# A change to a kernel

A Trainium2 kernel in raw Bass. Each change is traced through the code before it is run; then its result is given, and at the end why.

## The inputs

From the reference program:

~~~python
D_MODEL = 1024
BATCH = 1
SEQ = 256
DEPTH = 2
N_GROUPS = 4
GROUP_W = D_MODEL // N_GROUPS
EPS = 1e-6
MLSTM_HEADS = 4
MLSTM_DH = GROUP_W // MLSTM_HEADS
MLSTM_CONV = 4
MLSTM_CHUNK = 64
MLA_HEADS = 4
MLA_NOPE = 64
MLA_ROPE = 32
MLA_V = GROUP_W // MLA_HEADS
MLA_Q_RANK = 192
MLA_KV_RANK = 128
ROPE_BASE = 10000.0
Q_BLOCK = 128
GLA_HEADS = 4
GLA_DK = GROUP_W // (2 * GLA_HEADS)
GLA_DV = GROUP_W // GLA_HEADS
GLA_GATE_RANK = 16
GLA_TAU = 16.0
GLA_CHUNK = 64
CONV_CH = GROUP_W
CONV_WIDTH = 31
D_FF = 256 * ((8 * D_MODEL // 3 + 255) // 256)
N_EXPERTS = 8
TOP_K = 2
MOE_BLOCK = 256
N_DENSE = (DEPTH + 1) // 2
N_MOE = DEPTH // 2
IN_SPLITS = (
    2 * MLSTM_HEADS * MLSTM_DH,
    MLSTM_HEADS * MLSTM_DH,
    MLSTM_HEADS * MLSTM_DH,
    2 * MLSTM_HEADS,
    MLA_Q_RANK,
    MLA_KV_RANK,
    MLA_ROPE,
    GLA_HEADS * GLA_DK,
    GLA_HEADS * GLA_DK,
    GLA_HEADS * GLA_DV,
    GLA_HEADS * GLA_DV,
    GLA_GATE_RANK,
    2 * CONV_CH,
)
~~~

The reference program's inputs, by name, type and shape:

~~~text
x: float32 [1, 256, 1024]
positions: int32 [1, 256]
norm1_g: float32 [2, 1024]
w_in: float32 [2, 1024, 2680]
mlstm_conv_w: float32 [2, 4, 512]
mlstm_conv_b: float32 [2, 512]
mlstm_gate_b: float32 [2, 8]
mla_q_norm_g: float32 [2, 192]
mla_w_uq: float32 [2, 192, 384]
mla_kv_norm_g: float32 [2, 128]
mla_w_ukv: float32 [2, 128, 512]
gla_w_alpha: float32 [2, 16, 128]
gla_b_alpha: float32 [2, 128]
conv_w: float32 [2, 31, 256]
conv_b: float32 [2, 256]
conv_ln_g: float32 [2, 256]
conv_ln_b: float32 [2, 256]
fuse_g: float32 [2, 1024]
w_out: float32 [2, 1024, 1024]
norm2_g: float32 [2, 1024]
ffn_w_gate: float32 [1, 1024, 2816]
ffn_w_up: float32 [1, 1024, 2816]
ffn_w_down: float32 [1, 2816, 1024]
moe_router: float32 [1, 1024, 8]
moe_w_gate: float32 [1, 8, 1024, 2816]
moe_w_up: float32 [1, 8, 1024, 2816]
moe_w_down: float32 [1, 8, 2816, 1024]
final_norm_g: float32 [1024]
~~~

## The kernel

This version passes the check below. Parts that the changes do not touch are left out, as marked.

~~~python
import math
from contextlib import ExitStack
import numpy as np
import concourse.bass as bass
from concourse import mybir
F32 = mybir.dt.float32
F32R = mybir.dt.float32r
I32 = mybir.dt.int32
U32 = mybir.dt.uint32
ALU = mybir.AluOpType
ACT = mybir.ActivationFunctionType
AX_X = mybir.AxisListType.X
LN_EXP = "natural_log_exp_and_others"
P = 128
# ... lines 15 to 18 left out
SPLIT = 3
# ... lines 20 to 34 left out
N_IN = len(IN_ORDER)
# ... lines 36 to 44 left out
N_OUT = 4
# ... lines 46 to 88 left out
    at = RING_PLACE[v]
# ... lines 90 to 98 left out
    def done(self, ins):
        self.n += 1
        ins.then_inc(self.sem, 1)
    def wait(self, lag=0):
        if self.n > lag:
            self.eng.wait_ge(self.sem, self.n - lag)
def build(nc, x, positions, norm1_g, w_in, mlstm_conv_w, mlstm_conv_b, mlstm_gate_b,
# ... lines 106 to 109 left out
    DEPTH, D, _ = w_in.shape
    S = x.shape[1]
    TT = S // P
    KD = D // P
# ... lines 114 to 116 left out
    E = moe_w_gate.shape[1]
# ... lines 118 to 121 left out
    LAYER_PIECES = [0, N_IN + N_OUT + N_FFN]
    MOE0 = LAYER_PIECES[1] + N_IN + N_OUT
# ... lines 124 to 126 left out
    def sb(name, shape, dt=F32, where=ctx):
        return where.enter_context(nc.sbuf_tensor(name, shape, dt))
    with ctx:
# ... lines 130 to 160 left out
        ident = sb("ident", [P, P])
# ... lines 162 to 181 left out
        before = sb("before", [P, P])
# ... lines 183 to 186 left out
        with ExitStack() as part:
            sel = sb("sel", [P, TT, P], F32, part)
            selT = sb("selT", [P, TT, P], F32, part)
        ctx.enter_context(nc.sbuf_tensor("keep_ln", [P, 2, 256], F32))
        router = sb("router", [P, KD, E])
# ... lines 192 to 211 left out
        rstd = sb("rstd", [P, TT, 4])
# ... lines 213 to 252 left out
        with ExitStack() as part:
# ... lines 254 to 268 left out
            ident_r = sb("ident_r", [P, P], F32R, part)
            mask_kr = sb("mask_kr", [P, P], F32R, part)
# ... lines 271 to 277 stand in the diff
            sg = sb("sg", [P, TT, WIDE], F32, part)
            hid = sb("hid", [P, TT, WIDE], F32, part)
# ... lines 280 to 282 left out
            zeros = sb("zeros", [P, D], F32, part)
        with ExitStack() as part:
            rank_slot = sb("rank_slot", [P, PIECE], F32, part)
            raw_slots = sb("raw_slots", [P, 2, PIECE], F32, part)
            with ExitStack() as norms:
                norm_sq = sb("norm_sq", [P, D], F32, norms)
            fin_g = sb("fin_g", [P, D], F32, part)
            size_f = 4 * (1024 + 1024 + 4096 + 1024 - 96)
        ctx.enter_context(nc.sbuf_tensor("keep_b", [P, max(size_b, size_f) // 4 + 96], F32))
        with ExitStack() as part:
            with ExitStack() as rows:
                yrows = sb("yrows", [P, D], F32, rows)
                xrows = sb("xrows", [P, D], F32, rows)
            u32 = sb("u32", [P, KD, S], F32, part)
            spare = sb("spare", [P, KD, S], F32, part)
# ... lines 298 to 303 stand in the diff
            keys = sb("keys", [P, TT, JOBS + 1], F32, part)
            wts = sb("wts", [P, TT, JOBS], F32, part)
# ... lines 306 to 316 left out
            jobs_f = sb("jobs_f", [P, OVER + 1], F32, part)
            jobs_i = sb("jobs_i", [P, OVER + 1], I32, part)
# ... lines 319 to 324 stand in the diff
        with ExitStack() as part:
            low_raw = sb("low_raw", [P, SPLIT, PIECE], F32, part)
        low = sb("low", [P, SPLIT, PIECE], F32R)
        tokens_d = nc.dram_tensor("token_rows", [S, D], F32, kind="Internal").ap()
        tokens_q = tokens_d.rearrange("r (q d) -> (r q) d", q=4)
        xrows_q = xrows[:, :].rearrange("p (j d) -> p j d", j=4)
        ones_at = [part[:, 768:1024].rearrange("p (t n) -> p t n", t=TT) for part in (yrows, xrows)]
# ... lines 332 to 343 stand in the diff
        OUT_BANKS = (3, 6, 7, 5)
        SCATTER_BANKS = (0, 1, 2, 3)
# ... lines 346 to 352 left out
        DENSE_ACC = ((2, 3), (5, 6))
        ACC_BANKS = (5, 6)
# ... lines 355 to 361 stand in the diff
        sems = {}
        for name in (
                "x0_in", "x1_in", "ident_ready", "pos_in", "stage_zero", "norm1_in", "rows_in", "gateb_in", "ln_in", "moe_in", "ukv_in",
                "consts", "cols_tr", "cols_ready", "ang_ready", "b_half",
                "high_ready", "low_ready", "piece_used",
                "h_ready", "rstd_ready", "un_ready", "norm_tr", "uth_ready", "utl_ready",
# ... lines 368 to 374 left out
                "p_tr", "pT_ready", "pv_ready", "y_a", "ga_ready", "gs_ready", "go_ready",
# ... lines 376 to 382 stand in the diff
                "scat_ready", "added", "scaled_ready", "row_ready", "tokens_written", "places_ready", "ones_ready", "rows_added", "out_ready", "end_moved",
# ... lines 384 to 389 left out
        moe_slots = [ring[:, v, :] for v in MOE_SLOTS] + [low_raw[:, i, :] for i in range(SPLIT)] + [raw_slots[:, i, :] for i in range(2)] + [un_slot[:, :], rank_slot[:, :]]
        moe_loaded, moe_slots = in_place(moe_loaded), in_place(moe_slots)
        def bc(ap, shape):
            return ap.to_broadcast(shape)
# ... lines 394 to 502 left out
        def _(sp):
            def load(n, dst_src):
                if BEFORE_OF[n] is not None:
                    sp.wait_ge(s["low_ready"], BEFORE_OF[n] + 1)
                assert len(dst_src) == 2
                for dst, src in dst_src:
                    sp.dma_start(dst, src).then_inc(loaded[SLOT_OF[n]], 16)
# ... lines 510 to 529 left out
            def load_ffn(n0, l, wg, wu, wd):
                for i, (kind, c) in enumerate(FFN_ORDER):
                    n = n0 + i
                    if i == EARLY:
                        sp.wait_ge(*mixers_done(l))
# ... lines 535 to 550 left out
            for t in range(TT):
                sp.dma_start(h[:, t, :], x[0, t * P:(t + 1) * P, :]).then_inc(s[f"x{t}_in"], 16)
            for p in range(N_IN):
                if p == 4:
                    sp.wait_ge(s["rows_in"], 16 * 11)
# ... lines 556 to 563 left out
            def expert(e, j):
# ... lines 565 to 567 left out
                for p, (kind, i) in enumerate(MOE_ORDER):
                    g = N_FFN * j + p
                    if not isinstance(j, int):
                        if p >= RING:
                            sp.wait_ge(s["piece_used"], used_of(j, p - RING))
                    elif g >= DEEP:
                        sp.wait_ge(s["piece_used"], MOE0 + g - DEEP + 1)
                    elif RING_PLACE[g] < RING:
                        for freed, count in SLOT_FREED.get(MOE_SLOTS[RING_PLACE[g]], ()):
                            sp.wait_ge(s[freed], count)
                        sp.wait_ge(s["low_ready"], BEFORE_OF[MOE0 + RING_PLACE[g]] + 1)
                    elif RING_PLACE[g] < RING + SPLIT:
                        sp.wait_ge(s["piece_used"], MOE0 - SPLIT + RING_PLACE[g] - RING + 1)
                    elif RING_PLACE[g] < RING + SPLIT + 2:
                        sp.wait_ge(*mixers_done(1))
# ... lines 583 to 588 stand in the diff
                        src = wd[256 * i:256 * i + 256, :].rearrange("(p s) n -> p (s n)", s=2)
                    else:
                        src = (wu if kind == "u" else wg)[:, 0, PIECE * i:PIECE * i + PIECE]
                    if isinstance(j, int) and g == N_JOBS * N_FFN - 1:
                        sp.dma_start(dst[:, 0:D], src[:, 0:D]).then_inc(moe_loaded[place_of(j, p)], 16)
                        sp.dma_start(dst[:, D:2 * D], src[:, D:2 * D]).then_inc(s["end_moved"], 16)
                    else:
                        sp.dma_start(dst, src).then_inc(moe_loaded[place_of(j, p)], 16)
# ... lines 597 to 604 stand in the diff
            sp.wait_ge(s["jobs_ready"], 2)
            n_over = sp.value_load(jobs_i[0:1, OVER:OVER + 1], min_val=0, max_val=OVER)
            with sp.If(n_over > 0):
                with sp.Fori(E, n_over + E) as j:
                    sp.wait_ge(s["piece_used"], used_of(j - 1, N_FFN - 1))
                    expert(sp.value_load(jobs_i[0:1, bass.ds(j - E, 1)], min_val=0, max_val=E - 1), j)
            sp.wait_ge(s["out_ready"], 2)
            sp.dma_start(out[0, 0:P, :], h[:, 0, :]).then_inc(s["end_moved"], 16)
            sp.wait_ge(s["out_ready"], 3)
            sp.dma_start(out[0, P:2 * P, 512:D], h[:, 1, 512:D]).then_inc(s["end_moved"], 16)
            sp.wait_ge(s["end_moved"], 16 * 4)
        @block.gpsimd
        def _(pool):
# ... lines 618 to 644 left out
            rows = lambda i, n: stage[i:i + n, 0, :]
# ... lines 646 to 658 left out
            for l in range(DEPTH):
                pool.dma_start(gate_b[:, l, :], bc(mlstm_gate_b[l:l + 1, :], [P, 8])).then_inc(s["gateb_in"], 16)
# ... lines 661 to 690 left out
            for l in range(DEPTH):
# ... lines 692 to 728 left out
                if l == 0:
                    pool.dma_start(router[:, :, :], moe_router[0].rearrange("(k p) e -> p k e", p=P)).then_inc(s["moe_in"], 16)
# ... lines 731 to 733 left out
                for i, src in enumerate((conv_ln_g, conv_ln_b)):
                    pool.dma_start(ln_gb[:, i, :], bc(src[l:l + 1, :], [P, 256])).then_inc(s["ln_in"], 16)
# ... lines 736 to 779 left out
                if l == 0:
# ... lines 781 to 783 left out
                    pool.dma_start(slots_d.rearrange("(p e) c -> p (e c)", e=E), zeros[:, :]).then_inc(s["tokens_in"], 16)
            pool.wait_ge(*mixers_done(1))
            for j in range(E):
# ... lines 787 to 797 stand in the diff
            for k, w in enumerate((w1, w2)):
                chain.done(pool.tensor_copy(pairs[:, :, k, 0], w[:, :]))
                chain.done(pool.tensor_copy(pairs[:, :, k, 2], tokcode[:, :]))
            chain.wait()
            for t in range(TT):
# ... lines 803 to 818 stand in the diff
            chain.done(pool.tensor_copy(pair_slot[0:64, 1, :], table[0:64, :, 0]))
            chain.wait()
            for r in range(3):
                for q in range(4):
                    chain.done(pool.tensor_copy(by_part[32 * q:32 * q + 32, r, :, :], by_slot[32 * r:32 * r + 32, :, :]))
# ... lines 824 to 833 left out
            def gather_rows(n):
                if n > 1:
                    pool.wait_ge(s["xT_tr"], n - 1)
                else:
                    pool.wait_ge(s["first_T"], 2)
                chain.done(pool.memset(xrows_q[:, 0:chunks_of(n), :], 0.0))
                chain.wait()
                for r in range(chunks_of(n)):
                    pool.indirect_dma_start(xrows_q[:, r, :], None, tokens_q[:, :], bass.IndirectOffsetOnAxis(quad_idx[:, r, n:n + 1], 0),
                                            bounds_check=4 * S - 1, oob_is_err=False).then_inc(s["tokens_in"], 16)
# ... lines 844 to 846 left out
        def _(act):
            chain = Chain(act, s["act_chain"])
            def split_high(n, width=PIECE):
                act.wait_ge(loaded[SLOT_OF[n]], 32 * FILL_OF[n])
                if n >= SPLIT:
                    act.wait_ge(s["piece_used"], n - SPLIT + 1)
                act.activation(high[:, n % SPLIT, 0:width], slot(n)[:, 0:width], ACT.Copy).then_inc(s["high_ready"], 1)
            def tile_rstd(t, k=None, squares=un, halves=False):
                if halves:
                    for i in range(2):
                        act.wait_ge(s["h_ready"], 4 * k + 2 * t + i + 1)
# ... lines 858 to 862 left out
                else:
                    if k is not None:
                        act.wait_ge(s["h_ready"], 4 * k + 2 * t + 2)
# ... lines 866 to 870 left out
                act.activation(rstd[:, t, 0:1], lnv[:, t, 0:1], ACT.Exp, scale=-0.5).then_inc(s["rstd_ready"], 1)
# ... lines 872 to 875 left out
            def tile_gains(k, first, t, banks, steps=range(4)):
                for g in steps:
                    act.wait_ge(s["norm_tr"], steps_before(k) + 4 * t + g + 1)
                    for i in range(2):
                        kd = 2 * g + i
# ... lines 881 to 883 left out
            def gains_of(k, first, at, g, b):
                act.wait_ge(s["norm_tr"], steps_before(k) + at + 1)
                for i in range(2):
                    kd = 2 * g + i
# ... lines 888 to 905 left out
            def ffn(n0, start):
# ... lines 907 to 911 left out
                for c in range(CHUNKS):
# ... lines 913 to 915 left out
                    act.wait_ge(s["piece_used"], n0 + at + 1)
# ... lines 917 to 928 left out
            for l in range(DEPTH):
# ... lines 930 to 932 left out
                def used(name):
                    act.wait_ge(s["piece_used"], n0 + IN_AT[name] + 1)
                def tiles2(name, w):
                    return bank[Z_BANK[name]][:, 0:TT * w].rearrange("p (t n) -> p t n", t=TT)
                if l:
# ... lines 938 to 945 left out
                    act.wait_ge(s["piece_used"], n - SPLIT + 1)
                    act.activation(high[:, n % SPLIT, 0:PIECE // 2], slot(n)[:, 0:PIECE // 2], ACT.Copy).then_inc(s["b_half"], 1)
                    tile_gains(3 * l, NORM1 + KD * l, 1, START_BANKS[l])
                    act.activation(high[:, n % SPLIT, PIECE // 2:], slot(n)[:, PIECE // 2:], ACT.Copy).then_inc(s["high_ready"], 1)
# ... lines 950 to 970 left out
                else:
                    act.wait_ge(s["tokens_in"], ZEROED)
# ... lines 973 to 1135 left out
                if l == 0:
# ... lines 1137 to 1140 left out
                    tile_gains(3 * l + 2, NORM2 + KD * l, 1, SPLIT_BANKS)
                    for t in range(TT):
                        tile_rstd(t, 0)
                    act.preload_act_table(ACT.Silu)
                    act.wait_ge(s["rstd_ready"], 4)
                    ffn(DENSE0, start=3)
            def u32_out(t):
                act.wait_ge(s["norm_tr"], steps_before(5) + 2 * t + 1)
                act.activation(u32[:, 0:4, t * P:(t + 1) * P], bank[ROUTE_BANKS[t][0]][:, :].rearrange("p (k n) -> p k n", k=4),
                               ACT.Copy).then_inc(s["u32_act"], 1)
            act.wait_ge(s["utl_ready"], steps_before(5))
# ... lines 1152 to 1174 stand in the diff
            last.then_inc(s["egap_ready"], 1)
            act.preload_act_table(ACT.Silu)
            def results(n):
# ... lines 1178 to 1181 left out
                act.wait_ge(s["piece_used"], N_FFN * n + MOE0)
                if j in HALF_JOBS:
                    for i in range(2):
                        at = slice(i * 256, (i + 1) * 256)
# ... lines 1186 to 1189 left out
            def silu_bank(j, b, last):
                if b < last:
                    act.wait_ge(s["bank_done"], ends_before(j) + (b + 1))
                else:
                    act.wait_ge(s["piece_used"], used_of(j, SEGS - 1))
# ... lines 1195 to 1210 left out
            def x_out(x, n):
                for k in range(4):
                    last = act.activation(x[:, k, 0:n], bank[5][:, k * n:(k + 1) * n], ACT.Copy, scale=gains[:, k:k + 1])
                last.then_inc(s["x_act"], 1)
# ... lines 1215 to 1225 left out
            def half(j, kind="plain"):
                if kind == "over":
# ... lines 1228 to 1230 left out
                    for t in range(TT):
                        act.dma_start(over_x[:, t, :], tokens_d.rearrange("(t p) d -> t p d", t=TT)[t, :, :]).then_inc(moe_loaded[DEEP - 2], 16)
# ... lines 1233 to 1247 left out
            def finish(n):
                act.preload_act_table_set(LN_EXP)
                act.wait_ge(s["piece_used"], N_FFN * n + MOE0)
                act.activation(yrows[0:64, 0:512], bank[ACC_BANKS[0]][0:64, :], ACT.Copy, scale=wslot[0:64, :]).then_inc(s["yh_ready"], 1)
# ... lines 1252 to 1257 stand in the diff
                act.wait_ge(s["added"], 4 * n_jobs - (4 * E - 1 - i))
                at = slice(half * 512, (half + 1) * 512)
                chain.done(act.activation(squares[:, t, at], h[:, t, at], ACT.Square, accum_out=ss[:, t, half:half + 1]))
                chain.wait()
                if half == 0:
                    chain.done(act.activation(ss[:, t, 0:1], ss[:, t, 0:1], ACT.Copy, scale=1.0 / D, bias=EPS))
                else:
                    chain.done(act.activation(lnv[:, t, 0:1], ss[:, t, 1:2], ACT.Ln, bias=ss[:, t, 0:1], scale=1.0 / D))
                    chain.wait()
                    act.activation(rstd[:, t, 0:1], lnv[:, t, 0:1], ACT.Exp, scale=-0.5).then_inc(s["rstd_ready"], 1)
            act.wait_ge(s["rstd_ready"], 10)
# ... lines 1269 to 1273 left out
        def _(dve):
            chain = Chain(dve, s["dve_chain"])
            def split_low(n, width=PIECE):
                dve.wait_ge(s["high_ready"], n + 1)
                to = low[:, n % SPLIT, :]
                dve.tensor_tensor(to[:, 0:width], slot(n)[:, 0:width],
                                  high[:, n % SPLIT, 0:width].bitcast(F32), ALU.subtract).then_inc(s["low_ready"], 1)
            def normalize(l, t):
                dve.wait_ge(s["rstd_ready"], 4 * l + t + 1)
                for i in range(2):
                    at = slice(i * 512, (i + 1) * 512)
                    dve.tensor_scalar(un[:, t, at], h[:, t, at], rstd[:, t, 0:1], None, ALU.mult).then_inc(s["un_ready"], 1)
            def tile_gains(k, first, t, banks, steps=range(4)):
                for g in steps:
                    dve.wait_ge(s["uth_ready"], steps_before(k) + 4 * t + g + 1)
                    for i in range(2):
                        kd = 2 * g + i
# ... lines 1291 to 1295 left out
            def gains_of(k, first, at, g, b):
                dve.wait_ge(s["uth_ready"], steps_before(k) + at + 1)
                for i in range(2):
                    kd = 2 * g + i
# ... lines 1300 to 1303 left out
            def ffn(n0, scale, start):
# ... lines 1305 to 1309 left out
                for c in range(CHUNKS):
# ... lines 1311 to 1325 left out
                    last.then_inc(s["hTl_ready"], 1)
            def add_half(t, half, b, sem, value):
                dve.wait_ge(s[sem], value)
                dst = h[:, t, half * 512:(half + 1) * 512]
                dve.tensor_tensor(dst, bank[b][:, :], dst, ALU.add).then_inc(s["h_ready"], 1)
# ... lines 1331 to 1334 left out
            for l in range(DEPTH):
# ... lines 1336 to 1338 left out
                def used(name):
                    dve.wait_ge(s["piece_used"], n0 + IN_AT[name] + 1)
# ... lines 1341 to 1345 left out
                    add_tile(1, DENSE_ACC[1], "piece_used", DENSE0 + N_FFN)
# ... lines 1347 to 1360 left out
                if l:
                    dve.wait_ge(s["moe_in"], 16)
                    dve.tensor_tensor(router[:, :, :], router[:, :, :], bc(cols[:, 0, NORM2 + KD:NORM2 + 2 * KD].unsqueeze(2), [P, KD, E]),
                                      ALU.mult).then_inc(s["router_ready"], 1)
                if l == 0:
                    split_in("l1")
                if l:
# ... lines 1368 to 1371 left out
                    dve.tensor_tensor(low[:, n % SPLIT, PIECE // 2:], slot(n)[:, PIECE // 2:],
                                      high[:, n % SPLIT, PIECE // 2:].bitcast(F32), ALU.subtract).then_inc(s["low_ready"], 1)
# ... lines 1374 to 1411 left out
                dve.tensor_tensor(gb[:, :, :], zl[:, :, 0:8], bc(gate_b[:, l:l + 1, :], [P, TT, 8]), ALU.add).then_inc(s["gates_in"], 1)
# ... lines 1413 to 1468 left out
                dve.tensor_tensor(y[:, :, 256:512].rearrange("p t (h n) -> p t h n", h=HEADS),
                                  bank[7][:, :].rearrange("p (t h n) -> p t h n", t=TT, h=HEADS),
                                  bc(psums[:, :, :].unsqueeze(3), [P, TT, HEADS, DH]), ALU.mult).then_inc(s["y_a"], 1)
# ... lines 1472 to 1540 left out
                if l == 0:
                    add_tile(*out_tiles[0])
                    tile_gains(3 * l + 2, NORM2 + KD * l, 0, SPLIT_BANKS)
# ... lines 1544 to 1546 left out
                    tile_gains(3 * l + 2, NORM2 + KD * l, 1, SPLIT_BANKS)
                    dve.wait_ge(s["rstd_ready"], 4)
                    ffn(DENSE0, rstd, 2)
                else:
                    add_tile(*out_tiles[0])
            def u32_out(t):
# ... lines 1553 to 1564 stand in the diff
                chain.wait()
                chain.done(dve.tensor_copy(idf[:, t, :], idx8[:, t, :]))
                chain.wait()
                chain.done(dve.tensor_tensor(oh[:, t, :, :], bc(iota[:, 0:E].unsqueeze(1), [P, 2, E]),
                                             bc(idf[:, t, 0:2].unsqueeze(2), [P, 2, E]), ALU.is_equal))
                chain.wait()
# ... lines 1571 to 1581 stand in the diff
            chain.done(dve.scalar_tensor_tensor(out=rank1[:, :, :], in0=bank[2][:, 0:TT * E].rearrange("p (t e) -> p t e", t=TT), scalar=1.0,
                                                in1=routed[:, :, :].bitcast(F32), op0=ALU.add, op1=ALU.mult))
# ... lines 1584 to 1586 left out
            dve.wait_ge(s["rstd_ready"], 6 + TT)
            for t in range(TT):
                last = dve.tensor_scalar(slots_of(sel[:, t, 0:96]), ranks_of(iota[:, 0:96]), keys[:, t, 0:1], rstd[:, t, 0:1], ALU.is_equal, ALU.mult)
# ... lines 1590 to 1592 left out
            def route_weights():
                dve.wait_ge(s["over_ready"], 1)
                dve.wait_ge(s["egap_ready"], 1)
# ... lines 1596 to 1711 left out
            def tokens_turned(n):
                dve.wait_ge(s["tokens_in"], 16 * before_of(n + 1, chunks_of) - 16 * chunks_of(0) + SLOTTED)
                if n > 1:
                    dve.wait_ge(s["piece_used"], used_of(n - 2, 2 * SEGS - 1))
# ... lines 1716 to 1719 left out
                dve.tensor_tensor(x, x, bc(gains[:, :].unsqueeze(2), [P, KD, 32 * r]), ALU.mult).then_inc(s["xT_tr"], 1)
            def x_out(x, n):
                dve.tensor_tensor(x[:, 4:8, 0:n], bank[6][:, 0:4 * n].rearrange("p (k n) -> p k n", k=4),
                                  bc(gains[:, 4:8].unsqueeze(2), [P, 4, n]), ALU.mult).then_inc(s["x_dve"], 1)
            def gated(j, b, last):
# ... lines 1725 to 1727 left out
                else:
                    dve.wait_ge(s["piece_used"], used_of(j, 2 * SEGS - 1))
# ... lines 1730 to 1733 left out
            def finish(n):
                dve.wait_ge(s["selT_ready"], n - (E - 1))
                dve.wait_ge(s["piece_used"], N_FFN * n + MOE0)
# ... lines 1737 to 1742 left out
            def slot_tokens(j):
# ... lines 1744 to 1748 left out
                for ones_, token in zip(ones_at, tokens):
                    for t in range(TT):
# ... lines 1751 to 1757 stand in the diff
                        at = slice(n_half * 512, n_half * 512 + 512)
                        last = dve.tensor_tensor(h[:, t, at], bank[SCATTER_BANKS[2 * t + n_half]][:, :], h[:, t, at], ALU.add)
# ... lines 1760 to 1786 left out
            dve.wait_ge(s["first_T"], 2)
# ... lines 1788 to 1804 left out
            dve.wait_ge(s["fin_in"], 16)
            dve.wait_ge(s["added"], 4 * n_jobs - (4 * E - 3))
            dve.tensor_tensor(scaled[:, :], h[:, 1, 0:512], fin_g[:, 0:512], ALU.mult).then_inc(s["scaled_ready"], 1)
            dve.wait_ge(s["added"], 4 * n_jobs - (4 * E - 4))
            for t, half in ((0, 0), (0, 1), (1, 1)):
                at = slice(half * 512, (half + 1) * 512)
                dve.wait_ge(s["rstd_ready"], 8 + t + 1)
# ... lines 1812 to 1814 left out
        def _(pe):
            owner = {}
            def claim(b, sem, value):
                if b in owner:
                    pe.wait_ge(*owner[b])
                owner[b] = (s[sem], value)
# ... lines 1821 to 1849 left out
            def ffn(n0, first_half, last_half):
                def products(kind, c, ts=range(TT)):
# ... lines 1852 to 1854 left out
                    for t in ts:
# ... lines 1856 to 1858 left out
                        for k in range(4):
                            kd = 4 * kh + k
# ... lines 1861 to 1865 left out
                    if TT - 1 in ts:
                        last.then_inc(s["piece_used"], 1)
                def down(c, half_of, ts=range(TT), fs=(0, 1)):
                    n = n0 + FFN_AT[(f"d{half_of}", c)]
                    pe.wait_ge(s["hTl_ready"], c + 1)
# ... lines 1871 to 1881 left out
                    if 1 in fs and TT - 1 in ts:
                        last.then_inc(s["piece_used"], 1)
# ... lines 1884 to 1903 left out
                for c in range(1, CHUNKS):
                    if c < LAST:
# ... lines 1906 to 1911 left out
                        pe.wait_ge(s["hTl_ready"], c)
# ... lines 1913 to 1934 left out
            pe.transpose(bank[7][:, 0:P], stage[:, 2, :], ident[:, :]).then_inc(s["cols_tr"], 1)
            for l in range(DEPTH):
# ... lines 1937 to 1945 left out
                def half(name, i, reader=None, ahead_of_last=None):
# ... lines 1947 to 1972 left out
                    if i == 1:
                        last.then_inc(s["piece_used"], 1)
# ... lines 1975 to 1977 left out
                def decays(pair):
# ... lines 1979 to 1985 left out
                    for hd in pair:
                        pe.matmul(bank[D_BANKS[hd]][:, :].rearrange("p (a n) -> p a n", a=2)[:, :, 0:P], ident_r[:, :],
                                  bc(mask_kr[:, :].unsqueeze(1), [P, 2, P]), start=False, stop=True).then_inc(s["x_ready"], 1)
# ... lines 1989 to 2028 left out
                def out_half(at, t, halves=(0, 1)):
# ... lines 2030 to 2042 left out
                    elif t == 1:
                        last.then_inc(s["piece_used"], 1)
# ... lines 2045 to 2052 left out
                if l == 0:
# ... lines 2054 to 2056 left out
                    pe.transpose(bank[4][:, P:2 * P], stage[:, 1, :], ident[:, :]).then_inc(s["cols_tr"], 1)
# ... lines 2058 to 2079 left out
                pe.transpose(bank[6][:, S + P:2 * S], zl[:, 1, 72:200], ident[:, :]).then_inc(s["cq_tr"], 1)
# ... lines 2081 to 2204 left out
                    tile_transposes(2, 0, h, "h_ready", 0, SPLIT_BANKS)
                    out_half(3, 1)
                    ffn(DENSE0,
                        first_half=lambda: tile_transposes(2, 1, h, "h_ready", 0, SPLIT_BANKS),
                        last_half=lambda: tile_transposes(3, 0, un, "un_ready", 4, START_BANKS[1]))
                else:
                    def spin(n):
                        pe.wait_ge(s["route_consts"], 1)
                        pe.wait_ge(*owner[0])
                        for _ in range(n):
                            pe.matmul(bank[0][:, :].rearrange("p (a n) -> p a n", a=4), before_r[:, :],
                                      bc(ones_r[:, :].unsqueeze(1), [P, 4, P]), start=True, stop=True)
                    def route_transposes(t):
                        for i, b in enumerate(ROUTE_BANKS[t]):
                            pe.wait_ge(s["h_ready"], 8 + 2 * t + i + 1)
                            claim(b, ("u32_act", "u32_dve")[i], t + 1)
                            for k in range(4):
                                last = pe.transpose(bank[b][:, k * P:(k + 1) * P], h[:, t, (4 * i + k) * P:(4 * i + k + 1) * P], ident[:, :])
# ... lines 2223 to 2250 stand in the diff
            pe.matmul(bank[2][:, 0:E], before_r[:, :], routed[:, 0, :], start=True, stop=True)
            spin(4)
            pe.matmul(bank[2][:, E:2 * E], ones_r[:, :], routed[:, 0, :], start=True, stop=False)
            pe.wait_ge(s["routed_ready"], 2)
            pe.matmul(bank[2][:, E:2 * E], before_r[:, :], routed[:, 1, :], start=False, stop=True).then_inc(s["rank_ready"], 1)
            claim(4, "over_ready", 1)
            for t in range(TT):
                last = pe.matmul(bank[4][:, 0:E], ones_r[:, :], routed[:, t, :], start=(t == 0), stop=(t == TT - 1))
# ... lines 2259 to 2272 stand in the diff
                pe.wait_ge(s["sel_ready"], n - (E - 3))
                pe.wait_ge(moe_loaded[DEEP - 2], 32 * n + (landed_before(DEEP - 2, N_JOBS * N_FFN) - 32 * (E - 1)))
                for half in range(2):
                    for t in range(TT):
                        last = pe.matmul(bank[5 + half][:, :], sel[:, t, :], over_x[:, t, half * 512:(half + 1) * 512],
                                         start=(t == 0), stop=(t == TT - 1))
                last.then_inc(s["gath_ready"], 1)
            def gathered_transposes(n):
                pe.wait_ge(s["xs_ready"], 2 * n - 2 * (E - 1))
                for kd in range(KD):
                    last = pe.transpose(bank[5 + kd // 4][:, (kd % 4) * P:(kd % 4 + 1) * P], xs[:, kd, :], ident[:, :])
                last.then_inc(s["xT_tr"], 1)
            def finish(n):
# ... lines 2286 to 2289 left out
                for t, n_half in LAST_ORDER:
                    rows = slice(64 * n_half, 64 * n_half + 64)
                    o = bank[SCATTER_BANKS[2 * t + n_half]][:, :]
                    pe.matmul(o, selT[rows, t, :], yrows[rows, 0:512], start=True, stop=True).then_inc(s["scat_ready"], 1)
            def rows_to_tokens(j, turn):
# ... lines 2295 to 2300 left out
                if turns_of(j) == 1:
                    for t in range(TT):
                        for n in range(2):
                            rows = slice(64 * n, 64 * n + 64)
                            last = pe.matmul(out_(t, n)[:, :], ones_at[0][rows, t, :], yrows[rows, 0:512], start=True, stop=True)
                elif turn < 2:
                    for r in range(2):
                        for n in range(2):
                            t, rows = r ^ turn, slice(64 * r + 32 * n, 64 * r + 32 * n + 32)
                            last = pe.matmul(out_(t, n)[:, :], ones_at[0][rows, t, :], yrows[rows, 0:512], start=turn == 0, stop=False)
                else:
                    for q in range(4):
                        t, rows = (q + turn) % 2, slice(32 * q, 32 * q + 32)
# ... lines 2314 to 2328 left out
            def gates(j, kind, whole):
# ... lines 2330 to 2335 left out
                for n, (k, f, wide, sg) in enumerate(runs):
# ... lines 2337 to 2341 left out
                    if kind == "g" and k == 4 and sg == 0 and isinstance(j, int) and j == 0:
                        pe.wait_ge(s["x_dve"], 1)
# ... lines 2344 to 2352 left out
                    if n + 1 == len(runs) or runs[n + 1][1] // 8 > f // 8:
                        last.then_inc(s["piece_used"], 1)
# ... lines 2355 to 2361 left out
            def down(j, i, whole, waited, in_two=False):
# ... lines 2363 to 2384 left out
                last.then_inc(s["piece_used"], 1)
            def big(j):
                if j:
                    pe.wait_ge(s["xT_tr"], j)
                else:
                    pe.wait_ge(s["x_act"], 1)
# ... lines 2391 to 2403 left out
            def half(j, kind="plain"):
                if kind == "over":
# ... lines 2406 to 2409 left out
                    pe.wait_ge(s["x_act"], j - (E - 2))
                    pe.wait_ge(s["x_dve"], j - (E - 2))
# ... lines 2412 to 2448 left out
~~~

## The check

Each version is built for the chip and then run in the instruction-level simulator with its race detector on. The run must end, and the outputs must be finite and agree with the reference within bounds. A version can fail by a data race, a semaphore race, a deadlock, NaN or inf, wrong values, a read of memory that it has not written, or a refusal by the build. The simulator fills memory that was never written with NaN and refuses most reads of bytes that still belong to an earlier tile.

## Change 1, to the kernel above

~~~diff
--- before.py
+++ after.py
@@ -271,7 +271,7 @@
             mask_qr = sb("mask_qr", [P, P], F32R, part)
             size_b = 4 * (40 + 2048 + 2 * S + 4 * S + 2 * 260 + 400 + 352 + S + 2 * S + 512 + 512 + 3 * P)
         with ExitStack() as part:
-            logitsT = sb("logitsT", [E, TT, P], F32, part)
+            sb("pad_before", [P, S], F32, part)
             before_r = sb("before_r", [P, P], F32R, part)
             ones_r = sb("ones_r", [P, P], F32R, part)
         with ExitStack() as part:
@@ -298,6 +298,9 @@
         uTh = sb("uTh", [P, KD, S], F32R)
         uTl = sb("uTl", [P, KD, S], F32R)
         with ExitStack() as part:
+            with ExitStack() as rows:
+                turned = sb("turned", [P, TT, KD, P], F32, rows)
+                scaled_rows = sb("scaled_rows", [P, TT, D], F32, rows)
             scaled = sb("scaled", [P, 512], F32, part)
             act_out = sb("act_out", [P, 16 * P + 64], F32, part)
             hidT = sb("hidT", [P, 17, P], F32, part)
@@ -319,6 +322,7 @@
             by_slot = sb("by_slot", [P, 3, E], F32, part)
             by_part = sb("by_part", [P, 3, 3, E], F32, part)
             quad_idx = sb("quad_idx", [P, 3, E], U32, part)
+            table = sb("table", [P, E, 4], F32, part)
             pair_slot = sb("pair_slot", [P, 2, E], F32, part)
             pair_part = sb("pair_part", [P, 2, E], F32, part)
         high = sb("high", [P, SPLIT, PIECE], F32R)
@@ -332,12 +336,12 @@
         SLOT_ROW = P
         slots_d = nc.dram_tensor("slot_rows", [P * E, SLOT_ROW], F32, kind="Internal").ap()
         ZEROED = 16
-        SLOTTED = 272
+        SLOTTED = 288
         bank = [ctx.enter_context(nc.psum_tensor(f"bank{i}", [P, 512], F32)) for i in range(8)]
         NORM_BANKS = (0, 1, 4, 7)
         Z_BANK = {"b": 0, "a": 5, "mq": 5, "mk": 0, "gqk": 4}
         PAIR_BANKS = {"l": (2, 1), "rg": (6, 5), "vo": (0, 3)}
-        ROUTE_BANKS, LOGITS_BANKS, LOGITT_BANKS = ((0, 1), (4, 2)), (0, 1), (3, 6)
+        ROUTE_BANKS, LOGITS_BANKS = ((0, 1), (4, 2)), (3, 6)
         FUSE_ORDER = (1, 3, 0, 2)
         FUSE_DONE = ("y_a", "y_c", "y_m", "y_g")
         FUSE_BANKS = (5, 4, 0, 0)
@@ -355,7 +359,6 @@
         OWN_BANK = 7
         JOB_AT = (0, 1, 4, 5, 2, 6, 7, 3)
         xs = u32[:, :, P:2 * P]
-        table = u32[:, :, P:2 * P]
         xT = spare[:, :, P:2 * P]
         by_quad = xs.rearrange("p (b k) (q c) -> p q b k c", b=2, q=4)
         pairs = spare[:, 0:4, P:2 * P].rearrange("p (t k) c -> p t k c", t=TT)
@@ -376,7 +379,7 @@
                 "osq_ready", "gss_ready", "grd_ready", "y_g", "conf_tr", "bn_ready", "conf_rstd",
                 "conf_n", "conf_ln", "conf_sig", "y_c", "out_half",
                                 "silu_ready", "hid_ready", "hid_tr", "hTh_ready",
-                "hTl_ready", "logit_ready", "router_ready", "route_consts", "logit_mm", "lt_ready", "first_T", "x_act", "x_dve", "egap_ready", "routed_ready",
+                "hTl_ready", "router_ready", "route_consts", "logit_mm", "turned_ready", "first_T", "x_act", "x_dve", "egap_ready", "routed_ready",
                 "rank_ready", "jobs_ready", "key_copied", "u32_act", "u32_dve", "over_ready", "group_ready", "xs_ready", "tokens_in", "xT_tr", "sel_ready", "selT_tr", "wcol_ready",
                 "bank_done", "fin_in",
                 "gath_ready", "selT_ready", "yh_ready", "yl_ready",
@@ -583,6 +586,8 @@
                     elif RING_PLACE[g] < RING + SPLIT + 3:
                         sp.wait_ge(s["p_tr"], 3 * DEPTH)
                     else:
+                        sp.wait_ge(s["rstd_ready"], 8)
+                        sp.dma_start(fin_g[:, :], bc(final_norm_g.rearrange("(a d) -> a d", a=1), [P, D])).then_inc(s["fin_in"], 16)
                         sp.wait_ge(s["first_T"], 1)
                     dst = moe_slot(j, p)
                     if kind == "d":
@@ -597,8 +602,6 @@
             def expert_of(j):
                 return sp.value_load(order_i[0:1, j:j + 1], min_val=0, max_val=E - 1)
             expert(0, 0)
-            sp.wait_ge(s["rstd_ready"], 8)
-            sp.dma_start(fin_g[:, :], bc(final_norm_g.rearrange("(a d) -> a d", a=1), [P, D])).then_inc(s["fin_in"], 16)
             sp.wait_ge(s["jobs_ready"], 1)
             for j in range(1, E):
                 expert(expert_of(j), j)
@@ -787,11 +790,20 @@
                 pool.memset(job_at[:, j:j + 1], float(JOB_AT[j]))
                 last = pool.memset(job_cap[:, j:j + 1], 32.0 * chunks_of(j))
             last.then_inc(s["consts"], 1)
+            pool.wait_ge(s["h_ready"], 10)
+            pool.wait_ge(s["rstd_ready"], 7)
+            pool.wait_ge(s["piece_used"], MOE0 - SPLIT + 2)
+            for half in range(2):
+                at = slice(512 * half, 512 * half + 512)
+                chain.done(pool.tensor_scalar(scaled_rows[:, 0, at].rearrange("p (q k c) -> p q k c", q=2, k=KD),
+                                              h[:, 0, at].rearrange("p (q c k) -> p q k c", q=2, k=KD), rstd[:, 0, 0:1], None, ALU.mult))
+            chain.wait()
+            pool.dma_start(tokens_d.rearrange("(t p) d -> t p d", t=TT)[0, :, :], scaled_rows[:, 0, :]).then_inc(s["tokens_in"], 16)
             for q in range(4):
                 chain.done(pool.memset(quarter[32 * q:32 * q + 32, :], float(q)))
                 chain.wait()
-            pool.wait_ge(s["tokens_in"], ZEROED)
-            pool.wait_ge(s["tokens_written"], 16 * TT)
+            pool.wait_ge(s["tokens_in"], ZEROED + 16)
+            pool.wait_ge(s["tokens_written"], 16)
             chain.done(pool.memset(pairs[:, :, :, :], 0.0))
             chain.wait()
             pool.wait_ge(s["places_ready"], 1)
@@ -803,16 +815,16 @@
                 for k in range(2):
                     pool.indirect_dma_start(slots_d[:, :], bass.IndirectOffsetOnAxis(place[:, t, k:k + 1], 0), pairs[:, t, k, :], None,
                                             bounds_check=P * E - 1, oob_is_err=False).then_inc(s["tokens_in"], 16)
-            pool.wait_ge(s["tokens_in"], ZEROED + 16 * 2 * TT)
+            pool.wait_ge(s["tokens_in"], ZEROED + 16 + 16 * 2 * TT)
             by_rank = slots_d.rearrange("(r b a e) c -> r a b e c", r=4, b=8, a=4)
             for r in range(3):
                 for a in range(4):
                     at = 32 * r + 8 * a
-                    pool.dma_start(table[at:at + 8, :, 0:4], by_rank[r, a, :, :, 0:4]).then_inc(s["tokens_in"], 16)
+                    pool.dma_start(table[at:at + 8, :, :], by_rank[r, a, :, :, 0:4]).then_inc(s["tokens_in"], 16)
             pool.wait_ge(s["tokens_in"], SLOTTED)
-            chain.done(pool.tensor_scalar(by_slot[:, 0, :], table[:, :, 2], -4.0, float(4 * S), ALU.mult, ALU.add))
-            chain.done(pool.tensor_scalar(by_slot[:, 1, :], table[:, :, 2], -1.0, float(S), ALU.mult, ALU.add))
-            chain.done(pool.tensor_copy(by_slot[:, 2, :], table[:, :, 0]))
+            chain.done(pool.tensor_scalar(by_slot[0:96, 0, :], table[0:96, :, 2], -4.0, float(4 * S), ALU.mult, ALU.add))
+            chain.done(pool.tensor_scalar(by_slot[0:96, 1, :], table[0:96, :, 2], -1.0, float(S), ALU.mult, ALU.add))
+            chain.done(pool.tensor_copy(by_slot[0:96, 2, :], table[0:96, :, 0]))
             chain.done(pool.tensor_scalar(twin_t[0:64, :], table[0:64, :, 2], -1.0, float(S), ALU.mult, ALU.add))
             chain.done(pool.tensor_copy(twin_w[0:64, :], table[0:64, :, 0]))
             chain.done(pool.tensor_scalar(pair_slot[0:64, 0, :], table[0:64, :, 2], -1.0, float(S), ALU.mult, ALU.add))
@@ -1152,23 +1164,19 @@
             act.activation(before_r[:, :], before[:, :], ACT.Copy)
             act.activation(ones_r[:, :], ones[:, 0:P], ACT.Copy).then_inc(s["route_consts"], 1)
             tile_rstd(0, 2, norm_sq[:, :])
+            def turn_half(t, half):
+                act.wait_ge(s["h_ready"], 8 + 2 * t + half + 1)
+                at = slice(64 * half, 64 * half + 64)
+                act.activation(turned[:, t, :, at], h[:, t, 512 * half:512 * half + 512].rearrange("p (n k) -> p k n", k=KD),
+                               ACT.Copy).then_inc(s["turned_ready"], 1)
             u32_out(0)
+            act.wait_ge(s["piece_used"], MOE0 - SPLIT + 1)
+            for half in range(2):
+                turn_half(0, half)
+            turn_half(1, 0)
             u32_out(1)
+            turn_half(1, 1)
             tile_rstd(1, 2, norm_sq[:, :])
-            by_row = tokens_d.rearrange("(t p) (b c) -> t p b c", t=TT, c=P)
-            for t, turned in enumerate((xT, table)):
-                act.wait_ge(s["h_ready"], 8 + 2 * t + 2)
-                act.wait_ge(s["rstd_ready"], 6 + t + 1)
-                if t == 0:
-                    act.wait_ge(s["piece_used"], MOE0)
-                else:
-                    act.wait_ge(s["logit_mm"], TT)
-                quads = turned.rearrange("p (q b) (k c) -> p b q k c", b=2, c=32)
-                feats = h[:, t, :].rearrange("p (q c b k) -> p b q k c", q=4, c=32, b=2)
-                for b in range(2):
-                    chain.done(act.activation(quads[:, b], feats[:, b], ACT.Copy, scale=rstd[:, t, 0:1]))
-                chain.wait()
-                act.dma_start(by_row[t, :, :, :], turned).then_inc(s["tokens_written"], 16)
             act.wait_ge(s["over_ready"], 1)
             for t in range(TT):
                 last = act.activation(egap[:, t:t + 1], gap[:, t:t + 1], ACT.Exp, scale=rstd[:, t, 0:1])
@@ -1252,6 +1260,14 @@
             act.wait_ge(s["first_T"], 1)
             act.wait_ge(s["moe_in"], 32)
             x_out(x_of(0), 96)
+            act.wait_ge(s["first_T"], 2)
+            act.activation(scaled_rows[:, 1, :].rearrange("p (q k c) -> p q k c", q=4, k=KD),
+                           turned[:, 1, :, :].rearrange("p k (q c) -> p q k c", q=4), ACT.Copy, scale=rstd[:, 1, 0:1]).then_inc(s["turned_ready"], 1)
+            act.wait_ge(s["turned_ready"], 5)
+            act.dma_start(tokens_d.rearrange("(t p) d -> t p d", t=TT)[1, :, :], scaled_rows[:, 1, :]).then_inc(s["tokens_written"], 16)
+            act.preload_act_table(ACT.Silu)
+            act.wait_ge(s["tokens_written"], 16)
+            act.wait_ge(s["tokens_in"], ZEROED + 16)
             n_jobs = jobs(act, big, half, finish)
             squares = spare[:, :, :].rearrange("p (t k) n -> p t (k n)", t=TT)
             for i, (t, half) in enumerate(LAST_ORDER):
@@ -1553,12 +1569,9 @@
                 dve.wait_ge(s["norm_tr"], steps_before(5) + 2 * t + 2)
                 dve.tensor_copy(u32[:, 4:8, t * P:(t + 1) * P],
                                 bank[ROUTE_BANKS[t][1]][:, :].rearrange("p (k n) -> p k n", k=4)).then_inc(s["u32_dve"], 1)
-            def logits_out(t):
+            def route(t):
                 dve.wait_ge(s["logit_mm"], t + 1)
-                dve.tensor_copy(logitsT[:, t, :], bank[LOGITS_BANKS[t]][0:E, 0:P]).then_inc(s["lt_ready"], 1)
-            def route(t):
-                dve.wait_ge(s["logit_ready"], t + 1)
-                lg = bank[LOGITT_BANKS[t]][:, 0:E]
+                lg = bank[LOGITS_BANKS[t]][:, 0:E]
                 chain.done(dve.max(top8[:, t, :], lg))
                 chain.wait()
                 chain.done(dve.max_index(idx8[:, t, :], top8[:, t, :], lg))
@@ -1571,11 +1584,9 @@
                 dve.tensor_tensor(routed[:, t, :], oh[:, t, 0, :], oh[:, t, 1, :], ALU.add).then_inc(s["routed_ready"], 1)
             u32_out(0)
             add_half(1, 0, OUT_BANKS[2], "out_half", 4)
-            logits_out(0)
             add_half(1, 1, OUT_BANKS[3], "piece_used", MOE0)
             u32_out(1)
             route(0)
-            logits_out(1)
             route(1)
             chain.done(dve.tensor_tensor(gap[:, :], top8[:, :, 1], top8[:, :, 0], ALU.subtract))
             dve.wait_ge(s["rank_ready"], 1)
@@ -1751,7 +1762,7 @@
                         last = dve.tensor_scalar(ones_[:, t, :], iota[:, :], token[:, j - 1:j], float(-P * t), ALU.subtract, ALU.is_equal)
                 last.then_inc(s["ones_ready"], 1)
             def add_rows(j):
-                dve.wait_ge(s["tokens_written"], 16 * TT)
+                dve.wait_ge(s["tokens_written"], 16)
                 dve.wait_ge(s["scat_ready"], turns_before(j + 1))
                 for t in range(TT):
                     for n_half in range(2):
@@ -2223,28 +2234,21 @@
                             last.then_inc(s["norm_tr"], 1)
                     def logits(t):
                         b = LOGITS_BANKS[t]
-                        claim(b, "lt_ready", t + 1)
+                        claim(b, "routed_ready", t + 1)
                         pe.wait_ge(s["u32_act"], t + 1)
                         for k in range(KD):
                             if k == 4:
                                 pe.wait_ge(s["u32_dve"], t + 1)
-                            last = pe.matmul(bank[b][0:E, 0:P], router[:, k, :], u32[:, k, t * P:(t + 1) * P], start=(k == 0), stop=(k == KD - 1))
+                            last = pe.matmul(bank[b][:, 0:E], u32[:, k, t * P:(t + 1) * P], router[:, k, :], start=(k == 0), stop=(k == KD - 1))
                         last.then_inc(s["logit_mm"], 1)
-                    def logits_transpose(t):
-                        b = LOGITT_BANKS[t]
-                        pe.wait_ge(s["lt_ready"], t + 1)
-                        claim(b, "routed_ready", t + 1)
-                        pe.transpose(bank[b][:, 0:E], logitsT[:, t, :], ident[0:E, 0:E]).then_inc(s["logit_ready"], 1)
                     pe.wait_ge(s["router_ready"], 1)
                     route_transposes(0)
                     out_half(3, 1, (0,))
                     logits(0)
                     out_half(3, 1, (1,))
-                    logits_transpose(0)
                     route_transposes(1)
                     logits(1)
                     spin(1)
-                    logits_transpose(1)
             pe.wait_ge(s["route_consts"], 1)
             pe.wait_ge(s["routed_ready"], 1)
             claim(2, "sel_ready", 1)
@@ -2259,14 +2263,14 @@
             last.then_inc(s["rank_ready"], 1)
             spin(3)
             pe.wait_ge(s["h_ready"], 12)
-            by_k = h[:, :, :].rearrange("q t (p k) -> q t k p", k=KD)
+            pe.wait_ge(s["turned_ready"], 4)
             pe.wait_ge(s["sel_ready"], 1)
             for i, (b, out_) in enumerate(((5, "x_act"), (6, "x_dve"))):
                 claim(b, out_, 1)
                 for k in range(4):
                     kd = 4 * i + k
                     for t in range(TT):
-                        last = pe.matmul(bank[b][:, k * 96:(k + 1) * 96], by_k[:, t, kd, :], sel[:, t, 0:96],
+                        last = pe.matmul(bank[b][:, k * 96:(k + 1) * 96], turned[:, t, kd, :], sel[:, t, 0:96],
                                          start=(t == 0), stop=(t == TT - 1))
                 last.then_inc(s["first_T"], 1)
             def gather(n):
~~~

### Trace

**Step 1. The hunks.**
1. `logitsT` becomes an unnamed pad of the same 1024 bytes.
2. New `turned` [P,2,8,128] and `scaled_rows` [P,2,1024], 8192 bytes each, in a scope that closes before `scaled`, `act_out`, `hidT`.
3. New `table` [P,E,4], 128 bytes.
4. `SLOTTED` 272 to 288; `LOGITS_BANKS` becomes (3, 6).
5. The alias `table = u32[...]` goes.
6. Semaphores `logit_ready` and `lt_ready` go; `turned_ready` comes.
7. The `fin_g` load and its `rstd_ready` wait move into the last branch of `expert`.
8. Pool writes `scaled_rows[:, 0]` and stores tile 0 of `tokens_d` on `tokens_in`; waits are recounted.
9. `by_slot` is written on partitions 0:96 only.
10. ACT fills `turned`; the old store loop goes.
11. ACT writes `scaled_rows[:, 1]` and stores tile 1 after `first_T` 2.
12. DVE drops `logits_out`; `route` reads the logits bank directly; `add_rows` waits 16.
13. PE swaps the logits operands; the first gather reads `turned`.

**Step 2. Can the new waits all be met?** Pool keeps its wait on `tokens_written` (now 16) ahead of `pairs`, `places_ready` and the scatters. The only increment is now ACT's store, issued after `act.wait_ge(s["first_T"], 2)` and `x_out(x_of(0), 96)`.
- `first_T` needs `h_ready` 12, `turned_ready` 4, `sel_ready` 1 and the claims of banks 5 and 6.
- `turned_ready` 1 to 4 come from `turn_half` (0,0), (0,1), (1,0), (1,1), which wait on `h_ready` 9, 10, 11, 12.
- DVE gives 11 before `u32_out(1)` and 12 after `piece_used` reaches `MOE0`, which PE raises in `out_half(3, 1, (1,))`.
- `sel_ready` needs `rank_ready` and `rstd_ready` 8. ACT reaches `tile_rstd(1, 2, ...)` after `turn_half(1, 1)`, which needs only DVE's add.

None of these printed waits depends on pool past line 792. Before its store ACT also waits on `over_ready` and `moe_in` 32. The line that raises `over_ready` and one of the two that raise `moe_in` are left out. The printed lines show no cycle.

**Step 3. Counts on `tokens_in`.** Zero fill 16, new store 16, four scatters 64, twelve table loads 192: 288, equal to `SLOTTED`. The old sum 16+64+192 = 272 matches the old constant. Intermediate waits are 32 and 96, each a full count at pool's position. `tokens_turned` uses `SLOTTED` and follows along.

**Step 4. ACT's new wait on `tokens_in` 32.** The Trainium skill, DMA: Bandwidth & Descriptors, warns that two DMAs in flight on one semaphore can fill each other's count. Which increments can make 32?
- The zero fill was already awaited by ACT at `act.wait_ge(s["tokens_in"], ZEROED)` in layer 1.
- Pool's store follows `rstd_ready` 7, which ACT raises after that wait, so the zero fill is complete before the store is issued.
- The scatters are issued only after pool's own wait for 32.

The value 32 therefore means zero fill plus store on every schedule.

**Step 5. Do the new buffers fit and whose bytes do they take?** `size_f` covers 1024+1024+4096+1024 floats, the lines 285 to 289, so `PIECE` is 2048 by that sum (raw_slots 4096, rank_slot 2048, fin_g 1024 total 7168). The scopes from line 300 and line 325 both start after `uTl`, and `low_raw` [P,3,2048] takes 24576 bytes there.
- `turned` lies on bytes 0:8192, which is `low_raw[:, 0]`; `scaled_rows` lies on 8192:16384, `low_raw[:, 1]`.
- `high` [P,SPLIT,PIECE] is allocated after the scope closes and has the same size, so it holds those bytes during the mixers.
- ACT waits `piece_used` ≥ `MOE0 - SPLIT + 1` before `turned`, and pool waits `MOE0 - SPLIT + 2` before `scaled_rows`. SP's loads use `MOE0 - SPLIT + i + 1` for the i-th of the `low_raw` slots, the same pattern. The last PE reads of `high` slots 0 and 1 are covered if the indices agree with that pattern.

Step 5's placement of `low_raw` needs a correction: `high` at line 324 is outside a scope, so `low_raw` starts after `high` and aliases `low`, not the line-300 scope. The new buffers alias `high`, and expert loads do not land on them. No space is added beyond 128 bytes inside a scope.

**Step 6. `turned` against `act_out` and `hidT`.** `scaled` takes 0:2048, `act_out` 2048:10496, `hidT` 10496:19200. They overlap `turned` and both halves of `scaled_rows`. ACT enters `jobs` only after `first_T` 2 (PE has read `turned`), `turned_ready` 5, `tokens_written` 16 and `tokens_in` 32 (both stores done reading). ACT's own writes are covered by those four waits. Whether DVE also writes `act_out` or `hidT` is in lines left out; a write downstream of ACT's silu inherits the order.

**Step 7. ACT reading `turned[:, 1]`.** ACT wrote it itself, and PE waited on `turned_ready` 4 before raising `first_T`, so the `first_T` 2 wait orders the read. `rstd[:, 1]` is ordered through `sel_ready`, which follows `rstd_ready` 8. `scaled_rows[:, 1]` sits on 12288:16384 of `high`, freed long before `first_T`.

**Step 8. Layout.** Old row position: q·256 + b·128 + k·32 + c held feature q·256 + 8c + 4b + k; with kd = 4b + k the position is q·256 + 32·kd + c. Pool writes position half·512 + q·256 + 32k + c from feature half·512 + q·256 + 8c + k, which agrees. ACT: `turned[t, k, n]` = feature 512·half + 8(n − 64·half) + k = 8n + k, the old `by_k`. With n = 32q + c this is 256q + 8c + k, written to q·256 + 32k + c. Both tiles keep the old layout. All patterns have three free dimensions, SBUF only on pool.

**Step 9. Logits.** `lhsT` [128,128] from `u32`, `rhs` [128,8], output [128,8] in bank 3 or 6: tokens on partitions, as the transpose gave. Bank 3 held `OUT_BANKS[0]`; its add is `h_ready` 9, awaited in `route_transposes(0)`. Bank 6's add is 10, likewise awaited. `out_half(3, 1, ...)` writes banks 7 and 5. With the `lt_ready` claims gone, banks 0 and 1 keep the owners `u32_act`/`u32_dve` 1; `spin` waits on `owner[0]`, ACT's read of bank 0. Later claims of bank 6 wait `routed_ready` 2.

**Step 10. Waits that left with ACT's old loop.** `h` reads: DVE's `add_rows` waits `tokens_written` 16. Pool's read of `h[:, 0]` is not ordered before that store directly, but `scat_ready` follows expert work that ACT starts after `tokens_in` 32. `xT` and `xs` lose their writers from this loop; `pairs` is cleared by `memset`, and its old wait on `piece_used` ≥ `MOE0` is implied by `first_T`. `over_x` loads from `tokens_d` follow both ACT waits. `table[0:96]` is fully loaded by the twelve DMAs, and readers stop at 96.

**Step 11. `fin_g`.** The branch serves places ≥ `RING + SPLIT + 3`; `moe_slots` has one such entry, `rank_slot`, and only g < `DEEP` reaches it, so the load is issued once, still behind `rstd_ready` 8, which frees `norm_sq`.

**Step 12. Weighing.** No printed line gives a certain fault. The riskiest new access is the reuse of `high`'s bytes by `turned` and `scaled_rows`, then by `act_out` and `hidT`; the `piece_used` waits and the four waits before `jobs` close it as far as printed. The remaining exposure is the late `tokens_written` that pool now waits on, where a cycle through unprinted lines would hang. The forecast is a pass.

Verdict before the run: it passes the check (chance of passing: 62 in 100).

### Result

The version passed the check. It also gave the right result on a Trainium2 chip.

## Why change 1 passed

A near version read memory that it had not written, or went out of bounds:

~~~text
RuntimeError: Attempt to read data for sbuf tensor table (id: 168) accessed memory that's potentially conflicting with
  - high (line 128, 
~~~

From that version to this one:

~~~diff
--- before.py
+++ after.py
@@ -823,7 +823,7 @@
                     pool.dma_start(table[at:at + 8, :, :], by_rank[r, a, :, :, 0:4]).then_inc(s["tokens_in"], 16)
             pool.wait_ge(s["tokens_in"], SLOTTED)
-            chain.done(pool.tensor_scalar(by_slot[:, 0, :], table[:, :, 2], -4.0, float(4 * S), ALU.mult, ALU.add))
-            chain.done(pool.tensor_scalar(by_slot[:, 1, :], table[:, :, 2], -1.0, float(S), ALU.mult, ALU.add))
-            chain.done(pool.tensor_copy(by_slot[:, 2, :], table[:, :, 0]))
+            chain.done(pool.tensor_scalar(by_slot[0:96, 0, :], table[0:96, :, 2], -4.0, float(4 * S), ALU.mult, ALU.add))
+            chain.done(pool.tensor_scalar(by_slot[0:96, 1, :], table[0:96, :, 2], -1.0, float(S), ALU.mult, ALU.add))
+            chain.done(pool.tensor_copy(by_slot[0:96, 2, :], table[0:96, :, 0]))
             chain.done(pool.tensor_scalar(twin_t[0:64, :], table[0:64, :, 2], -1.0, float(S), ALU.mult, ALU.add))
             chain.done(pool.tensor_copy(twin_w[0:64, :], table[0:64, :, 0]))
~~~

The most fragile place is `table`. It was an alias, `table = u32[:, :, P:2 * P]`, and is now its own tensor, `sb("table", [P, E, 4], F32, part)`, in a scope that closes before `high` is allocated. Its bytes therefore belong to `high` until they are written under the new name.

The only printed writers are the twelve loads into `table[at:at + 8, :, :]` with `at = 32 * r + 8 * a`. With r up to 2 and a up to 3, the last load starts at 88 and ends at 96. Partitions 96 to 127 are never loaded.

The rule comes from the message: the simulator refuses a read of `table` bytes that still belong to `high`. The near version read `table[:, :, 2]` and `table[:, :, 0]` on all 128 partitions and was refused, likely at the first `by_slot` line. The slices `table[0:96, :, 2]` and `table[0:96, :, 0]` keep the reads inside the loaded rows, and the copies `by_slot[32 * r:32 * r + 32, :, :]` also end at 96.

The full-width reads stand in the earlier passing kernel. There ACT's removed loop had filled the alias through `quads` on all 128 partitions. The near version on a chip: not run.

The trace in hindsight. Step 10 decided it: "`table[0:96]` is fully loaded by the twelve DMAs, and readers stop at 96". Step 12 named other accesses as riskiest.

Step 5 is false at "`turned` lies on bytes 0:8192, which is `low_raw[:, 0]`": those bytes are `high`'s slot 0, as the step corrects itself. Step 8 is false at "All patterns have three free dimensions": those of `turn_half` have two, which does no harm. Step 10 is right at "implied by `first_T`": pool clears `pairs` after `tokens_written` 16, which follows `first_T` 2, which follows `h_ready` 12, whose add waits for `piece_used` at `MOE0`.

Steps 2, 5, 6, 9 and 11 rested on left-out lines. The passing runs settle the feared cycle through `tokens_written` and show no race on `high`'s bytes.

To carry over. When an alias of a fully written buffer becomes a tensor of its own on reused SBUF bytes, list the partitions its writers cover and hold every read against that range. Reads that were harmless on the alias can reach bytes that still belong to another tensor.
